# A change to a kernel

A Trainium2 kernel in raw Bass. Each change is traced through the code before it is run; then its result is given, and at the end why.

## The inputs

From the reference program:

~~~python
D_MODEL = 2048
BATCH = 1
SEQ = 256
DEPTH = 2
N_META = 16
N_A = DEPTH // 2
N_B = DEPTH - N_A
HG_KDIM = 128
HG_HEADS = D_MODEL // HG_KDIM
HG_FDIM = HG_HEADS * HG_KDIM
HG_VDIM = D_MODEL // HG_HEADS
CHUNK = 64
FOX_HEADS = 16
FOX_HDIM = D_MODEL // FOX_HEADS
Q_BLOCK = 128
EPS = 1e-6
MASK_VALUE = -1e30
DEPTH_2 = 1
D_MIX = D_MODEL
CONV_CH = D_MIX // 2
HEAD_DIM = 64
N_Q_HEADS = (D_MIX - CONV_CH) // HEAD_DIM
N_KV_HEADS = 2
GQA_GROUP = N_Q_HEADS // N_KV_HEADS
ATTN_CH = N_Q_HEADS * HEAD_DIM
KV_CH = N_KV_HEADS * HEAD_DIM
IN_COLS = 2 * CONV_CH + ATTN_CH + 2 * KV_CH
CONV_K = 31
WINDOW = 128
BLOCK = 128
ROT_DIM = HEAD_DIM // 4
ROPE_THETA = 500000.0
N_KEYS = 128
N_EXPERTS = N_KEYS * N_KEYS
PEER_HEADS = 8
PEER_KEY_DIM = 256
PEER_HALF = PEER_KEY_DIM // 2
PEER_TOPK = 16
PEER_CHUNK = 128
_drawn_inputs = setup_inputs
def setup_inputs(seed=0):
    out = dict(first_inputs(seed))
    for name, value in second_inputs(seed + 1).items():
        if name != "x":
            out[name + "_2"] = value
    return out
def setup_inputs(seed=0):
    import zlib
    import numpy as np
    out = dict(_drawn_inputs(seed))
    spreads = {}
    factors = {'gamma_lb': 3.989,
     'a_out_norm': 2.921,
     'kv_norm': 5.494,
     'fox_b_f': 3.08,
     'fox_k_norm': 7.097,
     'b_norm': 5.394,
     'b_q_norm': 7.122,
     'norm1_g_2': 9.299,
     'conv_ln_g_2': 28.96,
     'conv_ln_b_2': 30.04,
     'q_norm_g_2': 31.841,
     'k_norm_g_2': 32.836,
     'attn_sinks_2': 57.656,
     'norm2_g_2': 21.488,
     'b_in_2': 8.0,
     'conv_dw_b_2': 8.0}
    for name, (base, spread) in spreads.items():
        noise = np.random.default_rng([zlib.crc32(name.encode()), seed]).standard_normal(out[name].shape)
        drawn = base * np.exp(spread * noise) if base else spread * noise
        out[name] = __import__('jax').numpy.asarray(drawn.astype(out[name].dtype))
    for name, factor in factors.items():
        out[name] = (out[name] * factor).astype(out[name].dtype)
    return out
~~~

## The kernel

This version passes the check below. Parts that the changes do not touch are left out, as marked.

~~~python
from contextlib import ExitStack
import numpy as np
import concourse.bass as bass
from concourse import mybir
ALU = mybir.AluOpType
ACT = mybir.ActivationFunctionType
F32 = mybir.dt.float32
F32R = mybir.dt.float32r
BF16 = mybir.dt.bfloat16
U32 = mybir.dt.uint32
I32 = mybir.dt.int32
AX_X = mybir.AxisListType.X
P = 128
D = 2048
KT = D // P
META = 16
SEQ = 256
L = META + SEQ
# ... lines 19 to 33 left out
T_KV = T_AOUT + KT
# ... lines 35 to 37 left out
T_CONV = T_BOUT + KT
# ... lines 39 to 42 left out
T_PEERQ = T_WOUT + KT
EARLY = 32
# ... lines 45 to 48 left out
SEG = SUBKEYS // SEGS
N_UP = (SEG - EARLY, SEG)
UP_AT = (EARLY, 0)
UP_BEFORE = (0, SEG - EARLY)
# ... lines 53 to 59 left out
for _name, _n in (("a_norm", KT), ("gamma0", KT), ("gamma1", KT), ("a_out_norm", HEADS), ("kv_norm", KT),
                  ("k_norm", HEADS), ("b_norm", KT), ("q_norm", HEADS), ("norm1", KT), ("b_in", 26),
                  ("conv_w", CONV_T * TAPS), ("conv_b", CONV_T), ("ln_g", CONV_T), ("ln_b", CONV_T),
                  ("swq_g", 1), ("swk_g", 1), ("norm2", KT), ("b_f", 1), ("sinks", 16)):
# ... lines 64 to 74 left out
TAB_H = MASK_H + L
# ... lines 76 to 78 left out
def constants():
    c = np.zeros((P, N_CONSTS), np.float32)
    def put(name, a):
        at, n = CONSTS[name]
# ... lines 83 to 95 left out
    reset = np.ones(L, np.float32)
# ... lines 97 to 112 left out
    k1, k2 = np.arange(META + P)[None, :], np.arange(L)[None, :]
# ... lines 114 to 132 left out
        self.eng, self.sem, self.base, self.n = eng, sem, 0, 0
# ... lines 134 to 153 left out
    def __init__(self, base, i, s, turn=4):
        self.q = (base + s) % 4
        self.m = i * (turn // 4) + (base + s) // 4
        self.n = 4 * self.m + self.q
        self.k = self.n - (NATIVE if base >= T_WOUT else 0)
    def next(self):
        t = Tile.__new__(Tile)
        t.k = T_CONV if static(self.n) and self.n == T_WOUT - 1 else self.k + 1
        t.q = (self.q + 1) % 4
        t.m = self.m + (self.q == 3)
        t.n = self.n + 1
        return t
def build(nc, hT_in, params_in, consts_in, masks_in, pos_in, keys_in, w_in, u_in, v_in, out):
    with ExitStack() as ctx:
        def sem(name):
            return ctx.enter_context(nc.semaphore(name))
        def tensor(stack, name, shape, dt=F32, **kw):
            return stack.enter_context(nc.sbuf_tensor(name, shape, dt, **kw))
        params = tensor(ctx, "params", [P, N_PARAMS])
        consts = tensor(ctx, "consts", [P, N_CONSTS])
        rinv = tensor(ctx, "rinv", [P, L])
        root = tensor(ctx, "root", [P, L])
        e = Named()
        with ExitStack() as st:
            e.hid = tensor(st, "e_hid", [P, 2, SEQ])
        with ExitStack() as st:
            e.coef_hi = tensor(st, "e_coef_hi", [P, 2, SEQ], F32R)
        with ExitStack() as st:
            e.rest = tensor(st, "e_rest", [P, 2, SEQ])
        sq2 = tensor(ctx, "sq2", [P, 2, L])
        with ExitStack() as st:
            wlo = tensor(st, "wlo", [P, 4, D], F32R)
        raw = tensor(ctx, "raw", [P, 4, D])
        zt = tensor(ctx, "zeros", [P, P], F32R)
        token = tensor(ctx, "token", [P, 32])
        whi = tensor(ctx, "whi", [P, 4, D // 2], F32R)
# ... lines 190 to 196 stand in the diff
        bank_pair = [ctx.enter_context(nc.psum_tensor(f"banks{i}", [P, 2, 512], F32)) for i in (4, 6)]
        bank += [pair[:, i, :] for pair in bank_pair for i in range(2)]
        g = Named()
        with ExitStack() as st:
            (g.qr, g.fr, g.vr, g.zr, g.qs, g.fg, g.kk, g.zs, g.sq_q, g.sq_f, g.sq_z, g.logf, g.cum, g.dmid, g.dlast,
             g.e_mid, g.e_nmid, g.e_cum, g.e_last, g.qi, g.ki, g.qe, g.ks, g.osq, g.lnv, g.rn, g.on, g.mm) = (
                tensor(st, "g_" + name, [P, L]) for name in ("qr", "fr", "vr", "zr", "qs", "fg", "kk", "zs", "sq_q",
                                                             "sq_f", "sq_z", "logf", "cum", "dmid", "dlast", "e_mid",
                                                             "e_nmid", "e_cum", "e_last", "qi", "ki", "qe", "ks",
                                                             "osq", "lnv", "rn", "on", "mm"))
            g.v = tensor(st, "g_v", [P, 3, P])
            g.kst = tensor(st, "g_kst", [P, 3, P])
            g.att = tensor(st, "g_att", [P, MASK_H])
            g.state = tensor(st, "g_state", [P, NCH, P])
            g.lb = tensor(st, "g_lb", [P, KT])
            g.oml = tensor(st, "g_oml", [P, KT])
            g.tmp = tensor(st, "g_tmp", [P, 4, KT])
            g.mask = tensor(st, "g_mask", [P, TAB_H])
        f = Named()
        with ExitStack() as st:
            f.kT = tensor(st, "f_kT", [P, HEADS, L])
            f.vT = tensor(st, "f_vT", [P, HEADS, L])
            f.LF = tensor(st, "f_LF", [P, SEQ])
            f.LA = tensor(st, "f_LA", [P, SEQ])
            f.RA = tensor(st, "f_RA", [P, L])
            f.mask = tensor(st, "f_mask", [P, MASK_F])
            f.stat = tensor(st, "f_stat", [P, 8])
            f.qg = tensor(st, "f_qg", [P, HEADS])
            with ExitStack() as s2:
                (f.kr, f.ksq, f.lnv, f.rn) = (
                    tensor(s2, "fk_" + name, [P, L]) for name in ("kr", "ksq", "lnv", "rn"))
                (f.fx, f.fa, f.fl, f.fF, f.ones) = (
                    tensor(s2, "ff_" + name, [HEADS, L]) for name in ("fx", "fa", "fl", "fF", "ones"))
            with ExitStack() as s2:
                (f.qr, f.qn, f.zr, f.zz, f.mm) = (
                    tensor(s2, "fq_" + name, [P, SEQ]) for name in ("qr", "qn", "zr", "zz", "mm"))
                f.qsq, f.zsig, f.qrn = sq2[:, 0, 0:SEQ], sq2[:, 1, 0:SEQ], root[:, 0:SEQ]
                f.vs = tensor(s2, "f_vs", [P, L])
# ... lines 235 to 263 left out
        e.slots = tensor(ctx, "e_slots", [P, 2, SEQ, 2], BF16)
        e.slot_gate = root[:, 0:SEQ]
        e.gates = tensor(ctx, "e_gates", [P, 3, SEQ, 2], BF16)
        e.iota = tensor(ctx, "e_iota", [P, SUBKEYS], BF16)
# ... lines 268 to 276 left out
        with ExitStack() as st:
            st.enter_context(nc.sbuf_tensor("e_skip", [P, SPREAD_BYTES + N_ACT * SEQ], F32))
            e.coef = tensor(st, "e_coef", [P, SEG, SEQ])
        r = Named()
        with ExitStack() as st:
            st.enter_context(nc.sbuf_tensor("r_skip", [P, SPREAD_BYTES + N_ACT * SEQ + EARLY * SEQ], F32))
# ... lines 283 to 306 left out
        def lone(eng):
# ... lines 308 to 313 left out
            else:
                eng.tensor_tensor(token[:, k:k + 1], con("one"), con("one"), ALU.add)
# ... lines 316 to 332 left out
        evacuated = sem("evacuated")
# ... lines 334 to 345 left out
        cols_all, cols_q = slice(0, L), slice(META, L)
        block = ctx.enter_context(nc.Block())
# ... lines 348 to 358 left out
        def project(te, t, x, cols, skipped=0, ps=None, halves=(0, 1), counts=(1, 1)):
            n = cols.stop - cols.start
            need(te, evacuated, t.n - 1 - skipped)
            ps = bank[t.q % 2][:, 0:n] if ps is None else ps
            for half in halves:
# ... lines 364 to 367 left out
                for k in range(8):
                    kk = half * 8 + k
                    hi, lo = whi[:, slot, k * P:(k + 1) * P], wlo[:, t.q, kk * P:(kk + 1) * P]
                    te.matmul(ps, hi, x[0][:, kk, cols], start=(kk == 0), stop=False)
                    te.matmul(ps, hi, x[1][:, kk, cols], start=False, stop=False)
                    last = te.matmul(ps, lo, x[0][:, kk, cols], start=False, stop=(kk == KT - 1))
                last.then_inc(halves_done, counts[half])
        RESUMED = (T_WOUT, T_WOUT + 1)
        def project_fp32(te, t, x, n, pieces=range(KT)):
            if pieces[0] == 0:
                te.wait_ge(evacuated, t.n - 1)
                te.wait_ge(w_loaded[t.q], 16 * t.m + 16)
            ps = bank[t.q % 2][:, 0:n]
            for kk in pieces:
                last = te.matmul(ps, raw[:, t.q, kk * P:(kk + 1) * P], x[:, kk, 0:n], start=(kk == 0),
                                 stop=(kk == KT - 1))
                if kk % 8 == 7:
# ... lines 385 to 387 left out
        def proj_ps(t, n):
            return bank[t.q % 2][:, 0:n]
        SUM = bank[2]
# ... lines 391 to 393 left out
        OUT = ((T_AOUT, xb, cols_all, "kv_norm", xa, 1), (T_BOUT, xa, cols_q, "norm1", xn1, 3),
               (T_WOUT, xa, cols_q, "norm2", xb, 4))
# ... lines 396 to 398 left out
        def out_tensor(te, ch, spec):
# ... lines 400 to 409 left out
            ch.run(body, 0, KT // 4, 0)
            te.wait_ge(sq_added, ADDED_BEFORE[base] + KT)
# ... lines 412 to 414 left out
        def splits_next(base, j):
            return within(j, KT - 1 if base == T_BOUT else KT)
        def split_before(base, j):
            return base == T_WOUT and static(j) and j == 0
        def out_scalar(act, ch, spec):
            base, _, cols, gain, y, _ = spec
            n = cols.stop - cols.start
            def body(i):
                for s in range(4):
# ... lines 424 to 426 left out
                    if within(j - 1, KT):
                        act.wait_ge(evacuated, t.n)
# ... lines 429 to 439 left out
                    if static(j) and j == KT:
# ... lines 441 to 446 left out
        ADDED_BEFORE = {T_AOUT: 0, T_BOUT: KT, T_WOUT: 2 * KT}
        def out_vector(ve, ch, spec, halves):
            base, _, cols, gain, y, nroot = spec
            n = cols.stop - cols.start
            def body(i):
                for s in range(4):
                    j, t = out_steps(base, i, s)
                    if within(j - 1, KT):
                        ve.wait_ge(halves_done, 2 * t.n)
                        ve.tensor_tensor(at3(hT, j - 1, cols), one3(bank[(t.q + 3) % 4 % 2][:, 0:n]),
                                         at3(hT, j - 1, cols), ALU.add).then_inc(evacuated, 1)
# ... lines 458 to 460 left out
                    if within(j - 1, KT) and base != T_BOUT:
# ... lines 462 to 465 left out
                    if within(j - 1, KT):
# ... lines 467 to 469 left out
                        else:
                            ve.wait_ge(sq_added, ADDED_BEFORE[base] + j - 1)
                            ins = ve.tensor_tensor(root[:, 0:n], root[:, 0:n], sq2[:, (s - 1) % 2, 0:n], ALU.add)
                        ins.then_inc(sq_added, 1)
                    if static(j) and j == KT:
# ... lines 475 to 478 left out
            ve.reciprocal(rinv[:, 0:n], root[:, 0:n]).then_inc(rinv_done, 1)
# ... lines 480 to 511 left out
        B_VT, B_KT, B_AT, B_DS, B_O = bank[3], bank[4], bank[5], bank[6], bank[7]
        tok = [slice(META, META + P), slice(META + P, L)]
# ... lines 514 to 521 left out
        def hgrn_tensor(te, ch):
            te.wait_ge(inputs_in, IN_ALL)
            def squares(k):
                for kk in range(4):
                    last = te.matmul(SUM[:, 0:L], con("ones"), sqi[:, 4 * k + kk, :], start=(k + kk == 0),
                                     stop=(k + kk == 6))
# ... lines 528 to 541 left out
            def body(h):
# ... lines 543 to 548 left out
                if within(h - 2, HEADS):
                    te.wait_ge(osq_done, h - 1)
                    te.matmul(SUM[:, 0:L], con("ones"), g.osq[:], start=True, stop=True).then_inc(osum_done, 1)
                if within(p, HEADS):
                    te.wait_ge(evacuated, 4 * p + 3)
# ... lines 554 to 572 left out
                if within(p, HEADS):
# ... lines 574 to 578 left out
                    te.matmul(B_O[:, 0:L], zeros_l, xa[0][:, 0, :], start=True, stop=False)
# ... lines 580 to 602 left out
        def hgrn_scalar(act, ch):
            act.wait_ge(inputs_in, IN_ALL)
            for k in range(4):
                act.wait_ge(hT_loaded[k], 16)
                for kk in range(4 * k, 4 * k + 4):
                    act.activation(xa[0][:, kk, :], hT[:, kk, :], ACT.Copy, scale=par("a_norm", kk))\
# ... lines 609 to 619 left out
            act.activation(root[:], SUM[:, 0:L], ACT.Sqrt, bias=con("eps"), scale=1.0 / D).then_inc(root_done, 1)
            def body(h):
# ... lines 622 to 625 left out
                if within(h - 2, HEADS):
                    act.wait_ge(o_done, h - 1)
                    act.activation(g.osq[:], B_O[:, 0:L], ACT.Square).then_inc(osq_done, 1)
                if within(p, HEADS):
                    act.wait_ge(evacuated, 4 * p + 4)
# ... lines 631 to 646 left out
                if within(h - 2, HEADS):
                    act.wait_ge(osum_done, h - 1)
                    ch.link(act.activation(g.lnv[:], SUM[:, 0:L], ACT.Ln, bias=con("eps"), scale=1.0 / P))
# ... lines 650 to 657 left out
                if within(h - 2, HEADS):
                    act.wait_ge(m_done, h - 1)
                    lone(act)
                    act.activation(at3(xb[0], h - 2), one3(g.mm[:]), ACT.Copy).then_inc(mhi_done, 1)
# ... lines 662 to 664 left out
        def chunks(ap):
            return ap[:, META:L].rearrange("p (c t) -> p c t", t=CH)
        def hgrn_vector(ve, ch):
# ... lines 668 to 670 left out
            ch.link(ve.tensor_tensor(g.tmp[:, 0, :], par("gamma0", 0, KT), par("gamma1", 0, KT), ALU.max))
            ve.tensor_tensor(g.tmp[:, 2, :], par("gamma0", 0, KT), g.tmp[:, 0, :], ALU.subtract)
            ve.tensor_tensor(g.tmp[:, 3, :], par("gamma1", 0, KT), g.tmp[:, 0, :], ALU.subtract).then_inc(preset, 1)
# ... lines 674 to 678 left out
            for k in range(KT):
# ... lines 680 to 687 left out
            ch.link(ve.tensor_tensor(g.tmp[:, 2, :], g.tmp[:, 0, :], g.tmp[:, 1, :], ALU.add))
            ch.link(ve.reciprocal(g.tmp[:, 3, :], g.tmp[:, 2, :]))
            ch.link(ve.tensor_tensor(g.lb[:], g.tmp[:, 0, :], g.tmp[:, 3, :], ALU.mult))
            ch.link(ve.tensor_scalar(g.oml[:], g.lb[:], -1.0, 1.0, ALU.mult, ALU.add))
            ve.wait_ge(root_done, 1)
            ch.link(ve.reciprocal(rinv[:], root[:]))
            ve.wait_ge(mask_in, 16)
            def evac(t, dst):
                landed(ve, t)
                ve.tensor_tensor(dst[:], proj_ps(t, L), rinv[:], ALU.mult).then_inc(evacuated, 1)
            def body(h):
# ... lines 699 to 704 left out
                if within(p, HEADS):
                    ve.wait_ge(gates_done, 2 * h - 1)
                    ch.link(ve.tensor_scalar(g.fg[:], g.sq_f[:], g.oml[:, bass.ds(p, 1)], g.lb[:, bass.ds(p, 1)],
                                             ALU.mult, ALU.add))
                    ve.tensor_scalar(g.kk[:], g.fg[:], -1.0, 1.0, ALU.mult, ALU.add).then_inc(fg_done, 1)
# ... lines 710 to 712 left out
                    ch.link(ve.tensor_tensor_scan(g.cum[:], g.mask[:, MASK_H:TAB_H], g.logf[:], 0.0, ALU.mult, ALU.add))
# ... lines 714 to 724 left out
                if within(p, HEADS):
                    ve.wait_ge(exps_done, h)
                    ve.tensor_tensor(g.ks[:], g.kk[:], g.e_last[:], ALU.mult)
                    ve.tensor_tensor(g.ki[:], g.kk[:], g.e_nmid[:], ALU.mult)
                    ve.tensor_tensor(g.qi[:], g.qs[:], g.e_mid[:], ALU.mult)
                    ve.tensor_tensor(g.qe[:], g.qs[:], g.e_cum[:], ALU.mult).then_inc(factors_done, 1)
                if within(h - 2, HEADS):
                    ve.wait_ge(orn_done, h - 1)
                    ch.link(ve.scalar_tensor_tensor(g.on[:], B_O[:, 0:L], par("a_out_norm", h - 2), g.rn[:],
# ... lines 734 to 744 left out
                if within(h - 2, HEADS):
                    ve.wait_ge(mhi_done, 16 + h - 1)
                    ve.tensor_tensor(at3(xb[1], h - 2), one3(g.mm[:]), at3(xb[0], h - 2).bitcast(F32),
# ... lines 748 to 753 left out
                if within(p, HEADS):
                    ve.wait_ge(ds_done, h)
                    ch.link(ve.tensor_copy(g.state[:, 0, :], B_DS[:, 0:P]))
                    for c_ in range(1, NCH):
                        end = META + CH * c_ - 1
                        ins = ve.scalar_tensor_tensor(g.state[:, c_, :], g.state[:, c_ - 1, :],
                                                      g.e_cum[:, end:end + 1], B_DS[:, c_ * P:(c_ + 1) * P],
                                                      ALU.mult, ALU.add)
# ... lines 762 to 777 left out
        def kv_tensor(te, ch):
            def body(i):
                for u in range(2):
                    h = 2 * i + u
                    if within(h, HEADS):
# ... lines 783 to 788 left out
                        te.matmul(SUM[:, 0:L], con("ones"), f.ksq[:], start=True, stop=True).then_inc(ksum_done, 1)
            ch.run(body, 0, HEADS // 2, 0)
            project(te, Tile(T_FORGET, 0, 0), xa, cols_all)
        def kv_scalar(act, ch):
            def body(i):
                for u in range(2):
# ... lines 795 to 798 left out
                    if within(h - 1, HEADS):
                        act.wait_ge(ksum_done, h)
                        ch.link(act.activation(f.lnv[:], SUM[:, 0:L], ACT.Ln, bias=con("eps"), scale=1.0 / P))
                        act.activation(f.rn[:], f.lnv[:], ACT.Exp, scale=-0.5).then_inc(krn_done, 1)
                    if within(h, HEADS):
                        lone(act)
                        act.activation(at3(xb[0], h), at3(hT, h), ACT.Copy, scale=par("b_norm", h))\
                            .then_inc(x_hi_done, 1)
                        split_hi(act, tv.next())
                        act.wait_ge(evacuated, tk.n + 1)
# ... lines 809 to 813 left out
            act.wait_ge(evacuated, T_FORGET + 1)
# ... lines 815 to 817 left out
        def kv_vector(ve, ch):
            def body(i):
                for u in range(2):
                    h = 2 * i + u
                    tk, tv = Tile(T_KV, i, 2 * u), Tile(T_KV, i, 2 * u + 1)
                    if within(h - 1, HEADS):
                        pv_ = Tile(T_KV, i, 2 * u - 1)
                        landed(ve, pv_)
                        ve.tensor_tensor(at3(f.vT, h - 1), one3(proj_ps(pv_, L)), one3(rinv[:]), ALU.mult)\
                            .then_inc(evacuated, 1)
# ... lines 828 to 833 left out
                    if within(h, HEADS):
                        landed(ve, tk)
                        need(ve, kn_done, h)
                        ve.tensor_tensor(f.kr[:], proj_ps(tk, L), rinv[:], ALU.mult).then_inc(evacuated, 1)
                        split_lo(ve, tv.next(), 0)
                        ve.wait_ge(x_hi_done, SPLITS[T_KV] + h + 1)
                        ve.scalar_tensor_tensor(at3(xb[1], h), at3(hT, h), par("b_norm", h),
                                                at3(xb[0], h).bitcast(F32), ALU.mult, ALU.subtract)\
# ... lines 842 to 850 left out
            ve.tensor_tensor(f.fx[:], bank[tf.q % 2][0:HEADS, 0:L], rinv[0:HEADS, :], ALU.mult).then_inc(evacuated, 1)
            split_lo(ve, tf.next(), 0)
            ve.wait_ge(evacuated, T_FORGET + 1)
            ch.link(ve.tensor_scalar(f.fF[:], f.fx[:], par("b_f", rows=HEADS), 0.0, ALU.add, ALU.min))
            ve.wait_ge(fpart, 1)
            ch.link(ve.tensor_tensor(f.fl[:], f.fF[:], f.fa[:], ALU.subtract))
            ch.link(ve.tensor_tensor_scan(f.fF[:], con_row_ones, f.fl[:], 0.0, ALU.mult, ALU.add))
            ch.link(ve.memset(f.LF[32:32 + HEADS, :], 1.0))
            ve.tensor_copy(f.LF[0:HEADS, :], f.fF[:, META:L])
# ... lines 860 to 886 left out
        B_SC, B_PT, B_PM, B_FO = bank[3], bank[4], bank[5], bank[6]
        K0 = META + P
        GS = (slice(0, K0), slice(K0, MASK_F))
        def qz_tensor(te, ch):
            te.wait_ge(fpart, 2)
            def body(i):
                for u in range(2):
                    h = 2 * i + u
                    if within(h, HEADS):
                        project(te, Tile(T_QZ, i, 2 * u), xb, cols_q)
# ... lines 897 to 903 left out
                    if within(h - 1, HEADS):
# ... lines 905 to 907 left out
                        for n in range(2):
                            qs = slice(n * P, (n + 1) * P)
                            keys = slice(0, K0) if n == 0 else slice(0, L)
# ... lines 911 to 914 left out
                    if within(h, HEADS):
                        project(te, Tile(T_QZ, i, 2 * u + 1), xb, cols_q)
# ... lines 917 to 919 left out
                    if within(h - 1, HEADS):
# ... lines 921 to 923 left out
                        te.transpose(B_PM[:, 3 * P:4 * P], f.vs[:, K0:L], con("ident"))
# ... lines 925 to 933 left out
        def qz_scalar(act, ch):
            def body(i):
                for u in range(2):
# ... lines 937 to 949 left out
                    if within(h, HEADS):
                        split_hi(act, Tile(T_QZ, i, 2 * u + 1).next())
                        act.wait_ge(evacuated, Tile(T_QZ, i, 2 * u).n + 1)
# ... lines 953 to 966 left out
        def qz_vector(ve, ch):
            def body(i):
                for u in range(2):
                    h = 2 * i + u
                    tq, tz = Tile(T_QZ, i, 2 * u), Tile(T_QZ, i, 2 * u + 1)
                    if within(h - 1, HEADS):
# ... lines 973 to 975 left out
                        ve.tensor_tensor(f.zr[:], proj_ps(tp, SEQ), rinv[:, cols_q], ALU.mult).then_inc(evacuated, 1)
# ... lines 977 to 983 left out
                    if within(h, HEADS):
                        landed(ve, tq)
                        need(ve, qn_done, h)
                        ve.tensor_tensor(f.qr[:], proj_ps(tq, SEQ), rinv[:, cols_q], ALU.mult).then_inc(evacuated, 1)
                        split_lo(ve, tz.next(), 0)
                    if within(h - 1, HEADS):
                        ve.wait_ge(scores_done, h)
                        need(ve, pt_done, h - 1)
                        ch.link(ve.tensor_tensor(f.pr[:], B_SC[:, 0:MASK_F], f.mask[:], ALU.add))
                        ve.tensor_reduce(f.stat[:, 0:1], f.pr[:, GS[0]], AX_X, ALU.max, negate=True)
                        ve.tensor_reduce(f.stat[:, 1:2], f.pr[:, GS[1]], AX_X, ALU.max, negate=True)\
# ... lines 995 to 1043 left out
        def conv_tensor(te, ch):
            def body(i):
                for s in range(4):
                    t = Tile(T_CONV, i, s)
                    if static(t.n) and t.n == T_CONV:
                        te.wait_ge(xn1_done, KT)
                    project_fp32(te, t, xn1, SEQ)
            ch.run(body, 0, CONV_T // 2, 0)
        def conv_scalar(act, ch):
            def body(i):
                for u in range(2):
                    j = 2 * i + u
                    if within(j - 1, CONV_T):
                        act.wait_ge(evacuated, Tile(T_CONV, i, 2 * u).n)
# ... lines 1058 to 1063 left out
        def conv_steps(ve, ch, i, u, first):
            j = 2 * i + u
            if first:
                ve.wait_ge(csig_done, j)
                ve.scalar_tensor_tensor(c.hc[:, TAPS - 1:], c.ar[:], par("b_in", j - 1), c.sg[:], ALU.add, ALU.mult)\
# ... lines 1069 to 1072 left out
                ve.tensor_scalar(c.acc[:], c.hc[:, a0:a0 + SEQ], c.wt[:, a0:a0 + 1], par("conv_b", j - 1),
                                 ALU.mult, ALU.add).then_inc(tap_done, 1)
# ... lines 1075 to 1077 left out
            else:
                taps(ve, j, range(SIDE_TAPS + 12, TAPS - 1))
                ve.wait_ge(tap_done, j * MAIN_TAPS - 1)
                ve.scalar_tensor_tensor(c.acc[:], c.hc[:, TAPS - 1:], c.wt[:, TAPS - 1:TAPS], c.acc[:],
                                        ALU.mult, ALU.add).then_inc(cv_part, 1)
                ve.wait_ge(tap_done, j * MAIN_TAPS)
                ve.wait_ge(side_done, j)
                ve.tensor_tensor(c.acc1[:], c.acc1[:], c.side[:, 0, :], ALU.add).then_inc(acc1_done, 1)
                ve.wait_ge(cv_part, j)
                ve.wait_ge(acc1_done, j)
                ve.tensor_tensor(at3(c.cv, j - 1), one3(c.acc[:]), one3(c.acc1[:]), ALU.add).then_inc(cv_done, 1)
        def taps(ve, j, which):
            for k in which:
                acc = (c.acc, c.acc1)[k % 2]
                ve.wait_ge(tap_done, (j - 1) * MAIN_TAPS + k - SIDE_TAPS - 1)
                ve.scalar_tensor_tensor(acc[:], c.hc[:, k:k + SEQ], c.wt[:, k:k + 1], acc[:], ALU.mult, ALU.add)\
# ... lines 1094 to 1100 left out
        def side_sum(po, j):
            po.wait_ge(side_products_done, j)
            for m, w in enumerate((4, 2, 1)):
                ins = po.tensor_tensor(c.side[:, 0:w, :], c.side[:, 0:w, :], c.side[:, w:2 * w, :], ALU.add)
# ... lines 1105 to 1108 left out
        def conv_vector(ve, ch):
            ve.memset(c.hc[:], 0.0)
            ve.wait_ge(rinv_done, 2)
            def body(i):
                for u in range(2):
                    j = 2 * i + u
                    ta = Tile(T_CONV, i, 2 * u)
                    if within(j - 1, CONV_T):
# ... lines 1117 to 1119 left out
                        ve.tensor_tensor(c.gr[:], proj_ps(tp, SEQ), rinv[:, 0:SEQ], ALU.mult).then_inc(evacuated, 1)
                        conv_steps(ve, ch, i, u, True)
                    if within(j, CONV_T):
                        landed(ve, ta)
                        ve.tensor_tensor(c.ar[:], proj_ps(ta, SEQ), rinv[:, 0:SEQ], ALU.mult).then_inc(evacuated, 1)
# ... lines 1125 to 1144 left out
        PS_SUM, PS_ROT, PS_O = SUM[:, 0:SEQ], SUM[:, SEQ:2 * SEQ], bank[3][:, 0:SEQ]
        PS_SC = bank_pair[0][:, :, 0:MASK_S]
        PS_TR = bank_pair[1][:, :, 0:MASK_S]
        PS_V, PS_MEAN, PS_VAR = bank[3][:, 0:2 * P], bank[7][:, 0:SEQ], bank[6][:, 0:SEQ]
# ... lines 1149 to 1203 left out
        def wout_piece(te, tile, k0):
            t = Tile(T_WOUT, 0, tile)
            if k0 == 0:
                te.wait_ge(evacuated, t.n - 1)
                te.wait_ge(w_lo_done[0], t.k + 1)
                te.wait_ge(x_split, x_count("conv", CONV_T - 2))
            ps = bank[t.q % 2][:, 0:SEQ]
            for kk in (k0, k0 + 1):
                slot = 2 * t.q % 4
                hi, lo = whi[:, slot, kk * P:(kk + 1) * P], wlo[:, t.q, kk * P:(kk + 1) * P]
                te.matmul(ps, hi, xa[0][:, kk, 0:SEQ], start=(kk == 0), stop=False)
                te.matmul(ps, hi, xa[1][:, kk, 0:SEQ], start=False, stop=False)
                last = te.matmul(ps, lo, xa[0][:, kk, 0:SEQ], start=False, stop=False)
            if tile == 0 and k0 == 6:
                last.then_inc(halves_done, 1)
        def swa_tensor(te, ch):
# ... lines 1220 to 1227 left out
            project_q(0, range(KT))
# ... lines 1229 to 1275 left out
        def swa_scalar(act, ch):
            act.wait_ge(evacuated, T_SWK)
# ... lines 1278 to 1283 left out
            act.wait_ge(evacuated, T_SWK + 1)
# ... lines 1285 to 1290 left out
            act.wait_ge(evacuated, T_SWK + 2)
# ... lines 1292 to 1294 left out
            for s in range(1, NQ + 2):
                j = s - 1
                if j < NQ:
                    act.wait_ge(evacuated, T_SWQ + j + 1)
# ... lines 1299 to 1352 left out
        def swa_vector(ve, ch):
# ... lines 1354 to 1364 left out
            ve.tensor_tensor(c.gr[:], proj_ps(tp, SEQ), rinv[:, 0:SEQ], ALU.mult).then_inc(evacuated, 1)
# ... lines 1366 to 1371 left out
            ch.link(ve.tensor_scalar(c.qn[:], c.q1[:], 1.0 / two_pi, 12582912.0, ALU.mult, ALU.add))
            ch.link(ve.tensor_scalar(c.qn[:], c.qn[:], -12582912.0, None, ALU.add))
            for cc in (c1, c2, c3):
                ch.link(ve.scalar_tensor_tensor(c.q1[:], c.qn[:], -cc, c.q1[:], ALU.mult, ALU.add))
# ... lines 1376 to 1379 left out
            ve.tensor_tensor(c.kr[:], proj_ps(Tile(T_SWK, 0, 0), SEQ), rinv[:, 0:SEQ], ALU.mult).then_inc(evacuated, 1)
# ... lines 1381 to 1386 left out
            ve.tensor_tensor(c.vr[:], proj_ps(Tile(T_SWV, 0, 0), SEQ), rinv[:, 0:SEQ], ALU.mult).then_inc(evacuated, 1)
# ... lines 1388 to 1392 left out
            ch.link(ve.tensor_scalar(c.cos[:], c.cos[:], -2.0, 1.0, ALU.mult, ALU.add))
            ve.wait_ge(S.k_rot, 1)
            rotary(ve, ch, c.kn, c.kf, S.k_f)
            for s in range(1, NQ + 2):
                j = s - 1
                if j < NQ:
                    landed(ve, q_tile(j))
                    need(ve, S.q_bias, j)
                    ve.tensor_tensor(c.qr[:], proj_ps(q_tile(j), SEQ), rinv[:, 0:SEQ], ALU.mult)\
                        .then_inc(evacuated, 1)
                if s == 1:
                    ve.wait_ge(S.mean, 1)
                    ve.scalar_tensor_tensor(c.cv[:], one3(PS_MEAN).broadcast_to([P, CONV_T, SEQ]),
                                            -1.0 / (CONV_T * P), c.cv[:], ALU.mult, ALU.add).then_inc(S.cen, 1)
                j = s - 2
                if 0 <= j:
                    ve.wait_ge(S.ex, j + 1)
                    ch.link(ve.tensor_tensor(c.stat[:, :, 8:10], c.stat[:, :, 4:6], c.stat[:, :, 6:8], ALU.add))
# ... lines 1411 to 1422 left out
                if s in CONV_PAIR_AT:
                    k = CONV_PAIR_AT[s]
                    ve.wait_ge(S.csig, k // 2 + 1)
                    for kk in (k, k + 1):
                        last = ve.tensor_scalar(c.cv[:, kk, :], c.cv[:, kk, :], par("ln_g", kk), par("ln_b", kk),
                                                ALU.mult, ALU.add)
# ... lines 1429 to 1441 left out
                if j < NQ:
                    ve.wait_ge(S.sc, j + 1)
                    ve.tensor_reduce(c.stat[:, :, 0:1], PS_SC[:, :, BLOCKS[0]], AX_X, ALU.max, negate=True)
                    ch.link(ve.tensor_reduce(c.stat[:, :, 1:2], PS_SC[:, :, BLOCKS[1]], AX_X, ALU.max, negate=True))
                    ch.link(ve.tensor_tensor(c.stat[:, :, 2:4], c.stat[:, :, 0:2], both(c.nsink[:], j), ALU.min))
                    ve.tensor_tensor(c.stat[:, :, 12:14], c.stat[:, :, 2:4], both(par("sinks", 0, 16), j), ALU.add)\
# ... lines 1448 to 1452 left out
        def rotary(ve, ch, src, dst, done):
            ve.tensor_tensor(dst[:], src[:], c.cos[:], ALU.mult)
            ch.link(ve.tensor_tensor(c.t1[:], PS_ROT, c.sin[:], ALU.mult))
            ve.tensor_tensor(dst[:], dst[:], c.t1[:], ALU.add).then_inc(done, 1)
# ... lines 1457 to 1464 left out
        B_SUB = (bank[3], bank[4])
        R_BANKS = (0, 1, 5, 6)
        HEAD = 6
        TURN = 2 * HEAD
        KEY_AT, UP_KEPT = (0, 2), {1: 0, 3: 1, 4: 2, 5: 3}
# ... lines 1470 to 1472 left out
        def route_ps(q):
            return bank[R_BANKS[q]][:, 0:SEQ]
        def head_of(i, s):
            return 2 * i + s // HEAD
        def route_tensor(te, ch):
            te.wait_ge(rinv_done, 3)
            te.wait_ge(evacuated, T_PEERQ)
            def body(i):
                for s in range(TURN):
                    t, p = route_tile(i, s), s % HEAD
                    project(te, t, xb, slice(0, SEQ), skipped=2, ps=route_ps(t.q))
                    if p - 1 in KEY_AT:
                        w = KEY_AT.index(p - 1)
                        j = 2 * head_of(i, s) + w
                        te.wait_ge(evacuated, t.n)
# ... lines 1488 to 1493 left out
        def keep(act, t, h, p):
            u = 4 * h + UP_KEPT[p]
            act.wait_ge(evacuated, t.n + 1)
            lone(act)
            act.activation(at3(e.coef, u), one3(e.hid[:, UP_KEPT[p] % 2, :]), ACT.Gelu).then_inc(kept, 1)
# ... lines 1499 to 1513 left out
        def route_vector(ve, ch):
            def candidates():
                for n in range(GROUPS):
                    cand3 = r.cand[:, n, :].rearrange("p (a b) -> p a b", a=TOPK)
                    last = ve.tensor_tensor(
                        cand3, r.top[:, n, 0, :].rearrange("p (a b) -> p a b", b=1).broadcast_to([P, TOPK, TOPK]),
                        r.top[:, n, 1, :].rearrange("p (a b) -> p a b", a=1).broadcast_to([P, TOPK, TOPK]), ALU.add)
# ... lines 1521 to 1530 left out
            def gather(h, w):
# ... lines 1532 to 1541 left out
                dst = (e.e1, e.e2)[w]
                ch.link(ve.tensor_reduce(dst[:, :, bass.ds(h * TOPK, TOPK)], oh4, AX_X, ALU.add))
                if w:
                    ch.link(ve.tensor_copy(r.vals[:, :, bass.ds(h * TOPK, TOPK)], r.val[:]))
            def evacuate(t, h, p):
                landed(ve, t)
                if p in KEY_AT:
                    need(ve, R.sub, 2 * h + KEY_AT.index(p))
                    dst = r.qT[:]
                else:
                    need(ve, kept, 4 * h + UP_KEPT[p] - 1)
                    dst = e.hid[:, UP_KEPT[p] % 2, :]
                ve.tensor_tensor(dst, route_ps(t.q), rinv[:, 0:SEQ], ALU.mult).then_inc(evacuated, 1)
# ... lines 1555 to 1595 left out
            ch.link(ve.tensor_reduce(r.st[:, 0, :], g4, AX_X, ALU.add))
# ... lines 1597 to 1605 left out
        def top8(ve, ch, src, val, idx, tile=None):
# ... lines 1607 to 1618 left out
            ch.link(turns(ve, lambda n: ve.max(val(n)[:, 8:16], work[:, n, :])))
            ch.link(turns(ve, lambda n: ve.max_index(idx(n)[:, 8:16], val(n)[:, 8:16], work[:, n, :])))
        def top16(ve, ch, src, val, idx, tile):
            top8(ve, ch, src, val, idx, tile)
            next8(ve, ch, src(0).shape[1], val, idx)
        def route_pool(po, ch):
            def body(i):
                for s in range(TURN):
                    split_lo(po, route_tile(i, s).next(), 1)
            ch.run(body, 0, 4, 0)
        slots_tr, slots_in = sem("slots_tr"), sem("slots_in")
        one_set, cols_set = sem("one_set"), sem("cols_set")
        spread, spread_in = sem("spread"), sem("spread_in")
        gelu_done, coef_done = sem("gelu_done"), sem("coef_done")
        coef_hi_done, coef_split = sem("coef_hi_done"), sem("coef_split")
        flushed, stored = sem("flushed"), sem("stored")
        STEPS = SEQ // STEP
        def slots_tensor(te, ch):
            te.wait_ge(R.soft, 3)
            te.wait_ge(R.top, 16)
            for w, src in enumerate((e.e1, e.e2, e.gate)):
                for n in range(GROUPS):
                    last = te.transpose(bank[3 + w // 2][:, (w % 2 * GROUPS + n) * P:(w % 2 * GROUPS + n + 1) * P],
                                        src[:, n, :], con("ident"))
            last.then_inc(slots_tr, 1)
        def slots_scalar(act, ch):
            act.wait_ge(slots_tr, 1)
            for w in range(2):
                act.activation(e.slots[:, w, :, :],
                               bank[3][:, w * SEQ:(w + 1) * SEQ].rearrange("p (a b) -> p a b", b=1)
                               .broadcast_to([P, SEQ, 2]), ACT.Copy)
            act.activation(e.slot_gate, bank[4][:, 0:SEQ], ACT.Copy).then_inc(slots_in, 1)
        S_BANKS = (bank[3], bank[4])
        U_BANKS = R_BANKS
        FIRST_UP = T_U[1] % 4
        FLUSHED_AT = {b: n for n, b in enumerate((U_BANKS[FIRST_UP], 3, U_BANKS[(FIRST_UP + 1) % 4], 4,
# ... lines 1655 to 1661 stand in the diff
            upto = lambda k: min((8 * k + 4) // 5, STEPS)
            return range(upto(k), upto(k + 1)) if k >= 0 else ()
        def up_plan(g_):
            last = max(j for j in range(STATIC_UP) if steps_of(g_, j))
            end = STATIC_UP if N_UP[g_] == STATIC_UP else STATIC_UP - 1
            plan, hid, act, gated = [], 0, 0, 0
            for j in range(end + 1):
                gates = range(gated, min(gated + 5, act) if last < j < end else act if j == end else gated)
                gated = gates.stop
                hids, acts = [], []
                while act < hid and (act < N_ACT or act - N_ACT < gated):
                    acts.append(act)
                    act += 1
                while j >= UP_FIRST[g_] and hid < j and (hid < N_ACT + 2 or hid - N_ACT - 2 < gated) and hid - 2 < act:
                    hids.append(hid)
                    hid += 1
                    while act < hid and (act < N_ACT or act - N_ACT < gated):
                        acts.append(act)
                        act += 1
                rest = range(gated, j if j == end else gated)
                gated = rest.stop
                plan.append((gates, hids, acts, rest))
            assert hid == act == gated == end
            return plan
        def spread_step(te, g_, q):
            b, at = q % 2, q + g_ * STEPS
            te.wait_ge(cols_set, at + 1)
            need(te, spread_in, at - 1)
            if g_ and q < 2:
                te.wait_ge(flushed, 8 * (g_ - 1) + FLUSHED_AT[3 + b] + 1)
            for k in range(STEP):
                ps = S_BANKS[b][:, k * SEG:(k + 1) * SEG]
                for w in range(3):
                    last = te.matmul(ps, e.row[:, b, k, :], e.col[:, b, w, k, :], start=(w == 0), stop=(w == 2))
            last.then_inc(spread, 1)
        def up_project(te, t, ps):
            for half in range(2):
                te.wait_ge(w_lo_done[half], t.k + 1)
                slot = (2 * t.q + half) % 4
# ... lines 1701 to 1709 stand in the diff
                if j == UP_FIRST[0] and g_ == 0:
                    slots_tensor(te, ch)
                t = Tile(T_U[g_], j // 4, j % 4)
                if g_ and j < 4:
                    te.wait_ge(flushed, 8 * (g_ - 1) + FLUSHED_AT[U_BANKS[t.q]] + 1)
                else:
                    te.wait_ge(evacuated, t.n - g_ * SEG - 3)
                up_project(te, t, up_ps(t.q))
                for q in steps_of(g_, j):
                    spread_step(te, g_, q)
            if N_UP[g_] > STATIC_UP:
                with te.Fori(STATIC_UP // 4, N_UP[g_] // 4) as i:
                    for s in range(4):
                        t = Tile(T_U[g_], i, s)
                        te.wait_ge(evacuated, t.n - g_ * SEG - 3)
                        up_project(te, t, up_ps(t.q))
        multiplied = sem("multiplied")
        def spread_in_of(act, g_, q):
            first = EARLY if g_ == 0 else 0
            if g_ == 0:
                act.wait_ge(multiplied, q + 1)
            else:
                act.wait_ge(spread, q + g_ * STEPS + 1)
            act.activation(e.coef[:, first:SEG, q * STEP:(q + 1) * STEP],
                           S_BANKS[q % 2][:].rearrange("p (c e) -> p e c", c=STEP)[:, first:SEG, :], ACT.Copy)\
                .then_inc(spread_in, 1)
        def multiply_kept(ve, q):
            ve.wait_ge(spread, q + 1)
            if q == 0:
                ve.wait_ge(kept, EARLY)
            now = e.coef[:, 0:EARLY, q * STEP:(q + 1) * STEP]
            ve.tensor_tensor(now, S_BANKS[q % 2][:].rearrange("p (c e) -> p e c", c=STEP)[:, 0:EARLY, :], now,
                             ALU.mult).then_inc(multiplied, 1)
        def gelu(act, g_, j):
            act.wait_ge(evacuated, T_U[g_] - g_ * SEG + j + 1)
            need(act, coef_done, (j - N_ACT + 1 if j >= N_ACT else 0) + UP_BEFORE[g_])
            act.activation(e.act[:, j % N_ACT, :], e.hid[:, j % 2, :], ACT.Gelu).then_inc(gelu_done, 1)
        def up_scalar(act, ch, g_):
# ... lines 1748 to 1760 left out
            def body(i):
                for s in range(4):
# ... lines 1763 to 1765 left out
                    act.wait_ge(evacuated, t.n - g_ * SEG)
                    need(act, coef_done, j - 2 + UP_BEFORE[g_])
                    act.activation(e.act[:, (s + 1) % 2, :], e.hid[:, (s + 1) % 2, :], ACT.Gelu)\
                        .then_inc(gelu_done, 1)
                    if static(j) and j == N_UP[g_]:
                        break
            with act.Fori(STATIC_UP // 4, N_UP[g_] // 4) as i:
                body(i)
            body(N_UP[g_] // 4)
        def operands(ve, g_, q):
            b, at = q % 2, q + g_ * STEPS
            now = slice(q * STEP, (q + 1) * STEP)
            need(ve, spread, at - 1)
            ve.tensor_tensor(pairs(e.one[:, b, :, :]), keys(g_ * SEG, SEG), per_token(e.slots[:, 1, now, :], SEG),
                             ALU.is_equal).then_inc(one_set, 1)
            ve.tensor_tensor(pairs(e.row[:, b, :, :]), keys(0, SUBKEYS), per_token(e.slots[:, 0, now, :], SUBKEYS),
                             ALU.is_equal)
            ve.wait_ge(one_set, at + 1)
            for w in range(3):
                last = ve.tensor_tensor(pairs(e.col[:, b, w, :, :]), pairs(e.one[:, b, :, :]),
                                        per_token(e.gates[:, w, now, :], SEG), ALU.mult)
            last.then_inc(cols_set, 1)
        def pairs(ap):
            return ap.rearrange("p t (n b) -> p t n b", b=2)
        def keys(at, n):
            return e.iota[:, at:at + n].rearrange("p (t n b) -> p t n b", t=1, b=2).broadcast_to([P, STEP, n // 2, 2])
        def per_token(ap, n):
            return ap.rearrange("p t (n b) -> p t n b", n=1).broadcast_to([P, STEP, n // 2, 2])
        def gate_parts(ve, ch):
            ve.wait_ge(slots_in, 1)
            def twice(ap):
                return ap.rearrange("p (a b) -> p a b", b=1).broadcast_to([P, SEQ, 2])
            ch.link(ve.tensor_copy(e.gates[:, 0, :, :], twice(e.slot_gate)))
            ch.link(ve.tensor_tensor(e.rest[:, 0, :], e.slot_gate, e.gates[:, 0, :, 0], ALU.subtract))
            ch.link(ve.tensor_copy(e.gates[:, 1, :, :], twice(e.rest[:, 0, :])))
            ch.link(ve.tensor_tensor(e.rest[:, 1, :], e.rest[:, 0, :], e.gates[:, 1, :, 0], ALU.subtract))
            ch.link(ve.tensor_copy(e.gates[:, 2, :, :], twice(e.rest[:, 1, :])))
# ... lines 1803 to 1813 stand in the diff
            ve.tensor_tensor(at3(e.coef, k), one3(e.act[:, j % N_ACT, :]), at3(e.coef, k), ALU.mult)\
                .then_inc(coef_done, 1)
        def up_vector(ve, ch, g_):
            if g_ == 0:
                gate_parts(ve, ch)
                ve.wait_ge(w_lo_done[1], T_U[0] + UP_FIRST[0] + 1 - NATIVE)
            else:
                for q in steps_of(g_, 0):
                    operands(ve, g_, q)
                flush(ve, g_ - 1)
            last = max(j for j in range(STATIC_UP) if steps_of(g_, j))
            for j, (gates, hids, _, rest) in enumerate(up_plan(g_)):
                steps = steps_of(g_, j)
                if g_ == 0:
                    for q in steps_of(g_, j - 1):
                        multiply_kept(ve, q)
                if j or g_ == 0:
                    for q in steps[:1]:
                        operands(ve, g_, q)
                if j < STATIC_UP and (g_ or j >= UP_FIRST[0]):
                    both_lo(ve, Tile(T_U[g_], j // 4, j % 4).next())
                if j == last + 1:
                    ve.wait_ge(spread_in, STEPS * (g_ + 1))
                for k in gates:
                    gated(ve, g_, k)
                for k in hids:
                    hidden(ve, g_, k)
                if j or g_ == 0:
                    for q in steps[1:]:
                        operands(ve, g_, q)
                for k in rest:
                    gated(ve, g_, k)
            if N_UP[g_] == STATIC_UP:
                return
            def body(i):
                for s in range(4):
# ... lines 1850 to 1857 stand in the diff
                    k = UP_AT[g_] + j - 1
                    ve.tensor_tensor(at3(e.coef, k), one3(e.act[:, (s + 1) % 2, :]), at3(e.coef, k),
                                     ALU.mult).then_inc(coef_done, 1)
                    if static(j) and j == N_UP[g_]:
                        break
            with ve.Fori(STATIC_UP // 4, N_UP[g_] // 4) as i:
                body(i)
            body(N_UP[g_] // 4)
        def within_all(t, i):
            return not static(i) or t.n < TILES_ALL
        def down_tensor(te, ch, g_):
            te.wait_ge(evacuated, T_V[g_] - g_ * SEG)
            def body(i):
                for s in range(4):
                    j, t = 4 * i + s, Tile(T_V[g_], i, s)
                    te.wait_ge(coef_split, j + 1 + g_ * SEG)
                    begins = static(j) and j == 0
                    final = static(j) and j == SEG - 1
                    for half in range(2):
                        te.wait_ge(w_lo_done[half], t.k + 1)
                        slot = (2 * t.q + half) % 4
                        for k in range(8):
                            kk = half * 8 + k
                            ps = bank[kk // 2][:, kk % 2 * SEQ:(kk % 2 + 1) * SEQ]
                            hi, lo = whi[:, slot, k * P:(k + 1) * P], wlo[:, t.q, kk * P:(kk + 1) * P]
                            te.matmul(ps, hi, e.coef_hi[:, s % 2, :], start=(begins and kk % 2 == 0), stop=False)
                            te.matmul(ps, hi, e.coef_lo[:, s % 2, :], start=False, stop=False)
                            last = te.matmul(ps, lo, e.coef_hi[:, s % 2, :], start=False,
                                             stop=(final and kk % 2 == 1))
                            if final and g_ == SEGS - 1 and kk % 2 == 1:
                                last.then_inc(bank_final, 1)
                        if not (final and g_ == SEGS - 1):
                            last.then_inc(halves_done, 1)
            ch.run(body, 0, SEG // 4 - 1, 1)
        def down_scalar(act, ch, g_):
            def coef_hi(j, b):
                act.activation(one3(e.coef_hi[:, b, :]), at3(e.coef, j), ACT.Copy).then_inc(coef_hi_done, 1)
            act.wait_ge(coef_done, UP_BEFORE[g_] + N_UP[g_])
# ... lines 1896 to 1921 left out
        def flush_final(ve):
            for b in range(8):
# ... lines 1924 to 1926 left out
                ve.tensor_tensor(h2, bank[b][:].rearrange("p (a b) -> p a b", a=2), h2, ALU.add).then_inc(flushed, 1)
        def flush(ve, g_):
            ve.wait_ge(halves_done, 2 * (T_V[g_] + SEG))
            for b in FLUSHED_AT:
                h2 = hT[:, 2 * b:2 * b + 2, cols_q]
                need(ve, flushed, 8 * g_)
                ve.tensor_tensor(h2, bank[b][:].rearrange("p (a b) -> p a b", a=2), h2, ALU.add).then_inc(flushed, 1)
        @block.sync
        def _(sp):
# ... lines 1936 to 1965 left out
            for g_ in range(SEGS):
                weights(T_U[g_], T_V[g_],
                        lambda n: u_in[bass.ds(n - T_U[g_] + UP_BEFORE[g_], 1)].rearrange("a p c -> p a c"))
# ... lines 1969 to 2044 left out
def kernel(**inputs):
# ... lines 2046 to 2050 left out
    def tiles(w):
        n = w.shape[1] // P
        return w.reshape(KT, P, n, P).transpose(2, 1, 0, 3).reshape(n, P, D)
# ... lines 2054 to 2065 left out
    u = a["peer_u_2"].reshape(SUBKEYS, SUBKEYS, KT, P).transpose(1, 3, 2, 0).reshape(SUBKEYS, P, D)
    pq = tiles(a["peer_w_q_2"])
    first = [x for h in range(PEER_HEADS)
             for x in (pq[2 * h], u[4 * h], pq[2 * h + 1], u[4 * h + 1], u[4 * h + 2], u[4 * h + 3])]
# ... lines 2070 to 2077 left out
        at, n = PARAMS[name]
# ... lines 2079 to 2098 left out
    h0 = np.concatenate([a["meta"], a["x"][0]], 0).T.reshape(KT, P, L).transpose(1, 0, 2)
# ... lines 2100 to 2109 left out
    res = nc.dram_tensor("out", (P, KT, SEQ), F32, kind="ExternalOutput").ap()
# ... lines 2111 to 2113 left out
~~~

## The check

Each version is built for the chip and then run in the instruction-level simulator with its race detector on. The run must end, and the outputs must be finite and agree with the reference within bounds. A version can fail by a data race, a semaphore race, a deadlock, NaN or inf, wrong values, a read of memory that it has not written, or a refusal by the build. The simulator fills memory that was never written with NaN and refuses most reads of bytes that still belong to an earlier tile.

## Change 1, to the kernel above

~~~diff
--- before.py
+++ after.py
@@ -190,7 +190,8 @@
         hT = tensor(ctx, "hT", [P, KT, L])
         with ExitStack() as st:
             xn1 = tensor(st, "xn1", [P, KT, SEQ])
-        xb = (tensor(ctx, "xb_hi", [P, KT, L], F32R), tensor(ctx, "xb_lo", [P, KT, L], F32R))
+        xb_parts = tensor(ctx, "xb", [P, 2, KT, L], F32R)
+        xb = (xb_parts[:, 0, :, :], xb_parts[:, 1, :, :], xb_parts)
         innermost = ExitStack()
         xa = (tensor(innermost, "xa_hi", [P, KT, L], F32R), tensor(innermost, "xa_lo", [P, KT, L], F32R))
         bank = [ctx.enter_context(nc.psum_tensor(f"bank{i}", [P, 512], F32)) for i in range(4)]
@@ -1655,7 +1656,7 @@
                                                   U_BANKS[(FIRST_UP + 2) % 4], U_BANKS[(FIRST_UP + 3) % 4], 2, 7))}
         STATIC_UP = 32
         def up_ps(q):
-            return bank[U_BANKS[q % 4]][:, 0:SEQ]
+            return bank[U_BANKS[q % 4]][:].rearrange("p (a n) -> p a n", a=2)
         UP_FIRST = (3, 0)
         def steps_of(g_, j):
             k = j - UP_FIRST[g_]
@@ -1701,9 +1702,8 @@
                 for k in range(8):
                     kk = half * 8 + k
                     hi, lo = whi[:, slot, k * P:(k + 1) * P], wlo[:, t.q, kk * P:(kk + 1) * P]
-                    te.matmul(ps, hi, xb[0][:, kk, 0:SEQ], start=(kk == 0), stop=False)
-                    te.matmul(ps, hi, xb[1][:, kk, 0:SEQ], start=False, stop=False)
-                    last = te.matmul(ps, lo, xb[0][:, kk, 0:SEQ], start=False, stop=(kk == KT - 1))
+                    te.matmul(ps, hi, xb[2][:, :, kk, 0:SEQ], start=(kk == 0), stop=False)
+                    last = te.matmul(ps[:, 0, :], lo, xb[0][:, kk, 0:SEQ], start=False, stop=(kk == KT - 1))
                 last.then_inc(halves_done, 1)
         def up_tensor(te, ch, g_):
             for j in range(STATIC_UP):
@@ -1803,11 +1803,16 @@
         def both_lo(ve, t):
             for half in range(2):
                 split_lo(ve, t, half)
+        parts_added = sem("parts_added")
+        def both_parts(ve, n, dst, ps):
+            ve.tensor_reduce(dst, ps.rearrange("p a n -> p n a"), AX_X, ALU.add).then_inc(parts_added, 1)
+            ve.wait_ge(parts_added, n + 1)
+            ve.tensor_tensor(dst, dst, rinv[:, 0:SEQ], ALU.mult).then_inc(evacuated, 1)
         def hidden(ve, g_, j):
             t = Tile(T_U[g_], j // 4, j % 4)
             landed(ve, t)
             need(ve, gelu_done, j - 1 + UP_BEFORE[g_])
-            ve.tensor_tensor(e.hid[:, j % 2, :], up_ps(t.q), rinv[:, 0:SEQ], ALU.mult).then_inc(evacuated, 1)
+            both_parts(ve, UP_BEFORE[g_] + j, e.hid[:, j % 2, :], up_ps(t.q))
         def gated(ve, g_, j):
             ve.wait_ge(gelu_done, j + 1 + UP_BEFORE[g_])
             k = UP_AT[g_] + j
@@ -1850,8 +1855,7 @@
                     j, t = 4 * i + s, Tile(T_U[g_], i, s)
                     ve.wait_ge(halves_done, 2 * t.n)
                     need(ve, gelu_done, j - 2 + UP_BEFORE[g_])
-                    ve.tensor_tensor(e.hid[:, (s + 1) % 2, :], up_ps(t.q + 3), rinv[:, 0:SEQ],
-                                     ALU.mult).then_inc(evacuated, 1)
+                    both_parts(ve, UP_BEFORE[g_] + j - 1, e.hid[:, (s + 1) % 2, :], up_ps(t.q + 3))
                     if within(j, N_UP[g_]):
                         both_lo(ve, t.next())
                     ve.wait_ge(gelu_done, j + UP_BEFORE[g_])
~~~

### Trace

1. Hunks in order.
- Hunk 1: `xb_hi` and `xb_lo` become one tensor `xb` [P, 2, KT, L] F32R. `xb` is now a 3-tuple: two views and the whole tensor.
- Hunk 2: `up_ps` returns a whole bank as [P, 2, 256], for banks `U_BANKS = (0, 1, 5, 6)`.
- Hunk 3: in `up_project`, one matmul with 2×256 moving columns replaces two. The `lo` weight matmul goes to `ps[:, 0, :]`.
- Hunk 4: new semaphore `parts_added` and `both_parts` (reduce, wait, multiply). `hidden` calls it.
- Hunk 5: the loop body of `up_vector` calls it with `UP_BEFORE[g_] + j - 1`.

2. Layout of `xb`. Each old tensor took 16·272·4 = 17,408 bytes per partition, a multiple of 32. The joined one takes 34,816 bytes, the same total in the same place in the stack. `xb_parts[:, 0, :, :]` is [P, 16, 272] with the old strides. `project` reads `x[0][:, kk, cols]` and `x[1][:, kk, cols]`, so the third member does no harm there. `at3(xb[0], h)` now gets a view rather than a tensor. `at3` is not printed, and neither are the lines that use the `y` taken from `OUT`; a two-name unpack there would fail, but no printed line does that. Printed uses go by index: `at3(xb[1], h)`, `at3(xb[0], h - 2).bitcast(F32)`. Views are sliced again elsewhere too: `bank += [pair[:, i, :] ...]` followed by `bank[R_BANKS[q]][:, 0:SEQ]`.

3. Is the new moving operand legal? `xb[2][:, :, kk, 0:SEQ]` is [P, 2, 256]: partition dim first, then step 4352 with count 2, then step 1 with count 256. That is 512 columns, the limit the Trainium skill's tensor engine page gives for one moving operand, and 4352 fits a 16-bit step. Partitions come from dim 0 alone. The output is 512 fp32 = 2048 bytes, exactly one bank, and contiguous. Both operands remain F32R, written through F32R views.

4. Who writes the low part before the read? The old code read `xb[1][:, kk, 0:SEQ]` under the same waits. The new access covers precisely those bytes plus the hi bytes, so its writers and waits are the former ones.

5. Accumulation. At kk = 0, `start=True` on the full 512 columns clears the bank's bits and writes both halves. Then `lo` × hi goes to half 0 with `start=False`, where bits are set, so it adds. For kk = 1..15 the wide matmul adds to both halves. Half 0 ends as hi·xhi + lo·xhi, half 1 as hi·xlo. Their sum is the old result up to rounding order.
Half 1 never sees `stop=True`. Could a read of it be refused? The PSUM page says `last_mm` has no effect on the chip. `down_tensor` also sets stop only for `kk % 2 == 1`, and `flush` reads both halves of every bank, so an unstopped half is already read in the version that passes.

6. Who else holds columns 256..511 of banks 0, 1, 5, 6? During g_ = 0, spread uses `S_BANKS` = banks 3 and 4, and `slots_tensor` uses 3 and 4. Route uses 0:SEQ of the U banks on the same rotation. Earlier attention used banks 4 to 7, but route begins after `te.wait_ge(evacuated, T_PEERQ)`, downstream of the output projection that consumed those results.
For g_ = 1, each of the first four tiles waits `flushed >= FLUSHED_AT[bank] + 1`, and `flush` reads `bank[b][:]` whole, so both halves are free.
`down_tensor` g_ waits `evacuated >= T_V[g_] - g_ * SEG`, after every up tile is drained.

7. Bank reuse within up. Tile n waits `evacuated >= t.n - g_*SEG - 3`, meaning tile n-4, the bank's last owner, was evacuated. `evacuated` is now raised by the multiply, which issues only after `ve.wait_ge(parts_added, n + 1)`, hence after the reduce finished reading PSUM. Each rotation therefore still protects the full bank, and TensorE never writes a bank under the reduce.

8. Reduce operand. `ps.rearrange("p a n -> p n a")` is [P, 256, 2] with steps 1 and 256; AX_X folds the pair, giving [P, 256] for `dst`. The rank pattern matches `tensor_reduce(dst[:, :, bass.ds(...)], oh4, AX_X, ALU.add)`, which drops the last dim. Input and output are fp32, so no low-precision accumulation. VectorE may read PSUM; there is one PSUM input. The multiply has two SBUF inputs, both from partition 0.

9. Count of `parts_added`. N_UP = (32, 64) if SEG = 64; `SEG - EARLY` equals UP_BEFORE[1], and two N_UP entries with 128 subkeys give SEG = 64.
g_ = 0: `end` = 32, hidden j = 0..31, n = 0..31, waits 1..32.
g_ = 1: `end` = 31, hidden j = 0..30, n = 32..62, waits 33..63.
Loop i = 8, s = 0: j = 32, n = 32 + 31 = 63, wait 64, the 64th increment. Middle, i = 12, s = 2: j = 50, n = 81, wait 82; the increments so far are 32 + 50 = 82. Tail `body(16)`: j = 64, n = 95, wait 96, total 96. Every wait equals exactly the increments made, so it neither passes early nor hangs.

10. Is it a semaphore race? The only incrementer is the reduce just before on the same queue, and the next reduce issues after this wait. A single increment can meet each value.

11. `e.hid` hazards. In `hidden`, the reduce writes `e.hid[:, j % 2, :]` after `need(ve, gelu_done, j - 1 + UP_BEFORE[g_])`, so gelu j-2 has finished reading. In the loop, `need(gelu_done, j - 2 + ...)` covers index j-3, the last user of slot `(s + 1) % 2`. Gelu waits `evacuated`, raised by the multiply, so it cannot see the unscaled sum. The multiply reads `dst` after the reduce's completion, closing the same-engine read-after-write that the vector page warns of. In place, same shape, no partial overlap.

12. `halves_done` still rises once per half, on the `lo` matmul, the last of the half; the tensor engine page says matmuls complete in program order, so the wide matmul before it is done too. `landed` and `ve.wait_ge(halves_done, 2 * t.n)` retain their meaning.

13. Weighing. No fault appears in the printed lines. The riskiest new access is the reduce over a full PSUM bank while `evacuated` moved to a later instruction; `ve.wait_ge(parts_added, n + 1)` closes it. What remains open is hidden code handling `xb` as a pair or a tensor, plus one more semaphore. The forecast is a pass.

Verdict before the run: it passes the check (chance of passing: 87 in 100).

### Result

The version passed the check.

## Why change 1 passed

A near version was refused by the build:

~~~text
AssertionError: tensor_tensor: in0 and in1 cannot both be in PSUM; an instruction reads at most one non-scalar input from PSUM (copy one to SBUF first)
  line 2032, in _: up_vector(ve, ch, g_)
  line 1845, in up_vector: hidden(ve, g_, k)
  line 1815, in hidden: both_parts(ve, UP_BEFORE[g_] + j, e.hid[:, j % 2, :], up_ps(t.q))
  line 1808, in both_parts: ve.tensor_tensor(dst, ps[:, 0, :], ps[:, 1, :], ALU.add).then_inc(parts_added, 1)
~~~

From that version to this one:

~~~diff
--- before.py
+++ after.py
@@ -1806,5 +1806,5 @@
         parts_added = sem("parts_added")
         def both_parts(ve, n, dst, ps):
-            ve.tensor_tensor(dst, ps[:, 0, :], ps[:, 1, :], ALU.add).then_inc(parts_added, 1)
+            ve.tensor_reduce(dst, ps.rearrange("p a n -> p n a"), AX_X, ALU.add).then_inc(parts_added, 1)
             ve.wait_ge(parts_added, n + 1)
             ve.tensor_tensor(dst, dst, rinv[:, 0:SEQ], ALU.mult).then_inc(evacuated, 1)
~~~

The kernel now leaves two partial sums in one PSUM bank, hi and lo parts of the moving operand, and VectorE must add them. The easiest place to break was that add. `ve.tensor_reduce(dst, ps.rearrange("p a n -> p n a"), AX_X, ALU.add)` takes both halves through a single PSUM input of [P, 256, 2], so it stays legal.

The near version wrote `ve.tensor_tensor(dst, ps[:, 0, :], ps[:, 1, :], ALU.add)`. The build refused it: `in0 and in1 cannot both be in PSUM`. The rule comes from the message, and the Trainium skill's PSUM page agrees: given two PSUM tensor inputs, trn2 reads the second as zeros with no error. On a chip that would likely drop the xb lo contribution (not run).

The rest holds by printed lines. The wide matmul moves 2 × 256 = 512 fp32 columns, one 2 KiB bank. Its `start=(kk == 0)` covers both halves before `ps[:, 0, :]` is accumulated with `start=False`. `ve.wait_ge(parts_added, n + 1)` orders the in-place multiply after the reduce, and `evacuated` rises only on the multiply, so neither TensorE nor the Gelu runs ahead.

The trace in hindsight. The forecast was right. Step 8 decided it: it checked the reduce's shape, dtype and "one PSUM input", which is exactly the point where the near version was refused. Steps 7, 9 and 11 close the ordering; recounted, the waits are 1 to 32 for the first segment, 33 to 63, then 64 to 96, with 82 at j = 50.

Step 2 (`at3`, unpacking of `xb`), step 12 (`landed`) and part of step 6 rested on left-out lines; SEG = 64 in step 9 was inferred. The pass settles for the checker the hidden handling of the `xb` tuple, the extra semaphore, and reading the half without `stop=True`. It settles nothing about the chip.

To carry over. When a matmul is widened so that VectorE must combine two PSUM regions, count the combining instruction's PSUM tensor inputs (at most one), and check that the bank's release follows the last PSUM read and any in-place second step waits for the first.
